# A change to a kernel

A Trainium2 kernel in Tile. Each change is traced through the code before it is run; then its result is given, and at the end why.

## The inputs

From the reference program:

~~~python
D_MODEL = 2048
BATCH = 1
SEQ = 256
DEPTH = 1
GRID_W = 64
MEM_LEN = 256
Q_BLOCK = 128
ROPE_THETA = 10000.0
A_HEADS = 8
A_KV_HEADS = 2
A_GROUP = A_HEADS // A_KV_HEADS
A_HEAD_DIM = 128
A_WIDTH = A_HEADS * A_HEAD_DIM
B_HEADS = 8
B_Q_RANK = 512
B_KV_RANK = 512
B_NOPE = 128
B_ROPE = 64
B_V = 128
B_WIDTH = B_HEADS * B_V
MIX_WIDTH = A_WIDTH + B_WIDTH
COLS_QA = A_HEADS * A_HEAD_DIM
COLS_KA = A_KV_HEADS * A_HEAD_DIM
COLS_VA = A_KV_HEADS * A_HEAD_DIM
COLS_CQ = B_Q_RANK
COLS_CKV = B_KV_RANK
COLS_KR = B_ROPE
IN_COLS = COLS_QA + COLS_KA + COLS_VA + COLS_CQ + COLS_CKV + COLS_KR
SPLITS = (COLS_QA,
          COLS_QA + COLS_KA,
          COLS_QA + COLS_KA + COLS_VA,
          COLS_QA + COLS_KA + COLS_VA + COLS_CQ,
          COLS_QA + COLS_KA + COLS_VA + COLS_CQ + COLS_CKV)
MEM_HEADS = 4
MEM_HEAD_DIM = 128
MEM_WIDTH = MEM_HEADS * MEM_HEAD_DIM
D_FF = 4 * D_MODEL
ALPHA = (2.0 * DEPTH) ** 0.25
BETA = (8.0 * DEPTH) ** -0.25
LN_EPS = 1e-5
def setup_inputs(seed: int = 0) -> dict:
    key = jax.random.key(seed)
    ks = jax.random.split(key, 24)
    f32 = jnp.float32
    def w(k, fan_in, fan_out, scale=1.0):
        return jax.random.normal(k, (DEPTH, fan_in, fan_out), f32) * (fan_in ** -0.5) * scale
    def gain(k, n):
        return 1.0 + 0.02 * jax.random.normal(k, (DEPTH, n), f32)
    def bias(k, n):
        return 0.02 * jax.random.normal(k, (DEPTH, n), f32)
    return {
        "x": jax.random.normal(ks[0], (BATCH, SEQ, D_MODEL), f32),
        "mem": jax.random.normal(ks[1], (BATCH, MEM_LEN, D_MODEL), f32),
        "w_in": w(ks[2], D_MODEL, IN_COLS),
        "g_qa": gain(ks[3], A_HEAD_DIM),
        "g_ka": gain(ks[4], A_HEAD_DIM),
        "g_cq": gain(ks[5], B_Q_RANK),
        "w_uq": w(ks[6], B_Q_RANK, B_HEADS * (B_NOPE + B_ROPE)),
        "g_ckv": gain(ks[7], B_KV_RANK),
        "w_ukv": w(ks[8], B_KV_RANK, B_HEADS * (B_NOPE + B_V)),
        "w_out": w(ks[9], MIX_WIDTH, D_MODEL, BETA),
        "ln1_g": gain(ks[10], D_MODEL),
        "ln1_b": bias(ks[11], D_MODEL),
        "mem_ln_g": gain(ks[12], D_MODEL),
        "mem_ln_b": bias(ks[13], D_MODEL),
        "w_q_mem": w(ks[14], D_MODEL, MEM_WIDTH),
        "w_kv_mem": w(ks[15], D_MODEL, 2 * MEM_WIDTH),
        "w_o_mem": w(ks[16], MEM_WIDTH, D_MODEL, BETA),
        "ln2_g": gain(ks[17], D_MODEL),
        "ln2_b": bias(ks[18], D_MODEL),
        "w_mlp_in": w(ks[19], D_MODEL, D_FF, BETA),
        "w_mlp_out": w(ks[20], D_FF, D_MODEL, BETA),
        "ln3_g": gain(ks[21], D_MODEL),
        "ln3_b": bias(ks[22], D_MODEL),
    }
def setup_inputs(seed=0):
    import zlib
    import numpy as np
    out = dict(_drawn_inputs(seed))
    spreads = {}
    factors = {'g_qa': 8.0,
     'g_ka': 8.0,
     'g_cq': 8.0,
     'g_ckv': 8.0,
     'ln1_g': 2.848,
     'ln1_b': 2.895,
     'mem_ln_g': 8.0,
     'mem_ln_b': 26.151,
     'ln2_g': 7.607,
     'ln2_b': 7.651,
     'ln3_g': 7.657,
     'ln3_b': 7.822}
    for name, (base, spread) in spreads.items():
        noise = np.random.default_rng([zlib.crc32(name.encode()), seed]).standard_normal(out[name].shape)
        drawn = base * np.exp(spread * noise) if base else spread * noise
        out[name] = __import__('jax').numpy.asarray(drawn.astype(out[name].dtype))
    for name, factor in factors.items():
        out[name] = (out[name] * factor).astype(out[name].dtype)
    return out
~~~

## The kernel

This version passes the check below.

~~~python
from collections import deque
from contextlib import ExitStack
import numpy as np
import concourse.bass as bass
import concourse.tile as tile
from concourse import mybir
from concourse.masks import make_identity
from concourse._compat import with_exitstack
F32 = mybir.dt.float32
F32R = mybir.dt.float32r
BF16 = mybir.dt.bfloat16
AF = mybir.ActivationFunctionType
ALU = mybir.AluOpType
AX = mybir.AxisListType
P = 128
S = 256
D = 2048
KT = D // P
NB = S // P
DFF = 4 * D
HA, KVA, DH = 8, 2, 128
HB, ROPE = 8, 64
HM = 4
RANK = 512
ALPHA = 2.0 ** 0.25
LN_EPS = 1e-5
RMS_EPS = 1e-6
SC_A = float(DH) ** -0.5
SC_B = float(DH + ROPE) ** -0.5
CH = 16
NCH = DFF // P // CH
@with_exitstack
def encoder_kernel(ctx: ExitStack, tc: tile.TileContext, t, out):
    nc = tc.nc
    const = ctx.enter_context(tc.tile_pool(name="const", bufs=1))
    big = ctx.enter_context(tc.tile_pool(name="big", bufs=3))
    rawp = ctx.enter_context(tc.tile_pool(name="rawp", bufs=3))
    wsp = ctx.enter_context(tc.tile_pool(name="wsp", bufs=4))
    midp = ctx.enter_context(tc.tile_pool(name="midp", bufs=1))
    resp = ctx.enter_context(tc.tile_pool(name="resp", bufs=2))
    tmp = ctx.enter_context(tc.tile_pool(name="tmp", bufs=7))
    ptp = ctx.enter_context(tc.tile_pool(name="ptp", bufs=2))
    small = ctx.enter_context(tc.tile_pool(name="small", bufs=6))
    psA = ctx.enter_context(tc.tile_pool(name="psA", bufs=4, space=bass.MemoryType.PSUM))
    psT = ctx.enter_context(tc.tile_pool(name="psT", bufs=4, space=bass.MemoryType.PSUM))
    ident = const.tile([P, P], F32, name="ident")
    make_identity(nc, ident)
    mhalf = const.tile([P, 8], F32, name="mhalf")
    nc.gpsimd.memset(mhalf, -0.5)
    def f(ap):
        return ap.bitcast(F32)
    def acc_tile():
        return psA.tile([P, 512], F32, tag="acc", name="acc")
    def att_tile():
        return psT.tile([P, 512], F32, tag="att", name="att")
    def tmp_tile():
        return tmp.tile([P, 512], F32, tag="tmp", name="tmp")
    def raw_tile():
        return rawp.tile([P, 2048], F32, tag="raw", name="raw")
    def pin(ins, pinned):
        return tc.keep_in_program_order(ins) if pinned else ins
    def split(hi, lo, src, scale=None, pinned=False):
        if scale is None:
            pin(nc.scalar.activation(hi, src, AF.Copy), pinned)
            return pin(nc.vector.tensor_tensor(out=lo, in0=src, in1=f(hi), op=ALU.subtract), pinned)
        else:
            nc.scalar.activation(hi, src, AF.Copy, scale=scale)
            nc.vector.scalar_tensor_tensor(
                out=lo, in0=src, scalar=scale, in1=f(hi), op0=ALU.mult, op1=ALU.subtract)
    def rsqrt(src, n, scale, eps):
        v = small.tile([P, 8], F32, tag="rs_v", name="rs_v")
        nc.vector.tensor_scalar(out=v[:, :n], in0=src, scalar1=scale, scalar2=eps,
                                op0=ALU.mult, op1=ALU.add)
        r = small.tile([P, 8], F32, tag="rs_r", name="rs_r")
        nc.gpsimd.tensor_tensor(out=r[:, :n], in0=v[:, :n], in1=mhalf[:, :n], op=ALU.pow)
        return r[:, :n]
    side = deque()
    def pump(n=1):
        for _ in range(n):
            if side:
                side.popleft()()
    ones = const.tile([P, P], BF16, name="ones")
    nc.vector.memset(ones, 1.0)
    def busy(n):
        ps = acc_tile()
        for _ in range(n):
            tc.keep_in_program_order(
                nc.tensor.matmul(ps, ones, ones[:, None, :].broadcast_to([P, 4, P]),
                                 start=True, stop=True))
    busy(8)
    class Stream:
        def __init__(self, ap, fine=0, beside=1):
            self.ap, self.n, self.fine, self.beside, self.pinned = ap, 0, fine, beside, False
        def next(self, hi=None, lo=None):
            u, h = divmod(self.n, 2)
            size = self.ap.shape[2]
            w = size // 2
            if h == 0:
                self.raw = raw_tile()
            g = w // 2 if u < self.fine else w
            if u < self.fine:
                for i, o in enumerate(range(h * w, h * w + w, g)):
                    self.before(4 * u + 2 * h + i)
                    nc.sync.dma_start(self.raw[:, o:o + g], self.ap[u][:, o:o + g])
            elif h == 0:
                nc.sync.dma_start(self.raw[:, :size], self.ap[u])
            self.n += 1
            if hi is None:
                hi = wsp.tile([P, 1024], F32R, tag="w_hi", name="w_hi")
                lo = wsp.tile([P, 1024], F32R, tag="w_lo", name="w_lo")
            for o in range(0, w, g):
                split(hi[:, o:o + g], lo[:, o:o + g], self.raw[:, h * w + o:h * w + o + g],
                      pinned=self.pinned)
            pump(self.beside)
            return hi[:, :w], lo[:, :w]
    def mm3(ps, ah, al, bh, bl, start, stop):
        nc.tensor.matmul(ps, ah, bh, start=start, stop=False)
        nc.tensor.matmul(ps, ah, bl, start=False, stop=False)
        nc.tensor.matmul(ps, al, bh, start=False, stop=stop)
    def proj_tokens(stream, xt, nk, cols, before=None, by_block=None, wide=None, tiles=None):
        ps = [(tiles or acc_tile)() for _ in range(NB + bool(by_block))]
        parts, k = [], 0
        while k < nk:
            if before is not None:
                before(k)
            hi, lo = stream.next() if wide is None else wide(k)
            kk = hi.shape[1] // cols
            hi = hi.rearrange("p (k c) -> p k c", c=cols)
            lo = lo.rearrange("p (k c) -> p k c", c=cols)
            parts.append([(k + j, hi[:, j, :], lo[:, j, :]) for j in range(kk)])
            k += kk
            if not by_block:
                tokens_mm(ps, xt, parts.pop(), nk, 0, cols, range(NB))
        if by_block:
            half = cols // 2
            pieces = [(0, 0, cols, ps[0]), (1, 0, half, ps[1]), (1, half, half, ps[2])]
            for b, c, w, p_ in pieces:
                for part in parts:
                    tokens_mm({b: p_}, xt, part, nk, c, w, [b])
        else:
            pieces = [(b, 0, cols, ps[b]) for b in range(NB)]
        return pieces if by_block is not None else ps
    def tokens_mm(ps, xt, part, nk, c, w, blocks):
        for k, hi, lo in part:
            for b in blocks:
                o = b * P
                mm3(ps[b][:, :w], xt[:, k, o:o + P], xt[:, k, S + o:S + o + P],
                    hi[:, c:c + w], lo[:, c:c + w], k == 0, k == nk - 1)
    def cols_mm(ps, hi, lo, xt, k, nk):
        nc.tensor.matmul(ps, hi, xt[:, k, 0:S], start=k == 0, stop=False)
        nc.tensor.matmul(ps, hi, xt[:, k, S:2 * S], start=False, stop=False)
        nc.tensor.matmul(ps, lo, xt[:, k, 0:S], start=False, stop=k == nk - 1)
    def cols_wide(outs, hi, lo, xt, k, nk):
        def his():
            for i, ps in enumerate(outs):
                nc.tensor.matmul(ps, hi[:, i * P:(i + 1) * P], xt[:, k, :],
                                 start=k == 0, stop=k == nk - 1)
        def los():
            for i, ps in enumerate(outs):
                nc.tensor.matmul(ps[:, 0:S], lo[:, i * P:(i + 1) * P], xt[:, k, 0:S],
                                 start=False, stop=False)
        for part in ((los, his) if k == nk - 1 else (his, los)):
            part()
    def transpose_split(dst, src, k0, b, nk=4, width=P):
        ps = att_tile()
        for j in range(nk):
            nc.tensor.transpose(ps[:, j * P:(j + 1) * P], src[:, j * P:(j + 1) * P], ident)
        o = b * P
        v = ps[:, :nk * P].rearrange("p (k c) -> p k c", c=P)
        split(dst[:, k0:k0 + nk, o:o + P], dst[:, k0:k0 + nk, S + o:S + o + P], v)
    tab_a = resp.tile([P, D], F32, tag="res", name="tab_a")
    tab_b = resp.tile([P, D], F32, tag="res", name="tab_b")
    gcq, gckv = tab_a[:, 0:512], tab_a[:, 512:1024]
    tab = tab_a[:, 1024:2048].rearrange("p (i b c) -> p i b c", i=4, b=NB)
    cs_n, gr = tab_b[:, 0:512], tab_b[:, 512:1024]
    krt = tab_b[:, 1536:1792].rearrange("p (i b c) -> p i b c", i=2, b=NB)
    qrt = const.tile([P, 2, S], F32, name="qrt")
    gbt = const.tile([P, 3, 2, KT], F32, name="gbt")
    xt_t = big.tile([P, KT * 512], F32R, tag="big", name="xt")
    xt = xt_t.rearrange("p (k c) -> p k c", c=512)
    x_raw = big.tile([P, 8192], F32, tag="big", name="x_raw")
    def load_x(k):
        n = 1 if k < 2 else 0 if k % 2 else 2
        if not n:
            return
        src = x_raw[:, k * S:(k + n) * S]
        nc.sync.dma_start(src, t["xT"][k // 4][:, (k % 4) * S:(k % 4 + n) * S])
        split(xt[:, k:k + n, 0:S], xt[:, k:k + n, S:2 * S], src.rearrange("p (k c) -> p k c", c=S))
    def load_tables():
        nc.sync.dma_start(cs_n, t["rope_a"])
        nc.sync.dma_start(gr, t["g_qk"].partition_broadcast(P))
        nc.sync.dma_start(krt, t["rope_kr"])
        for i in range(4):
            cs = cs_n[:, (i % 2) * 256:(i % 2) * 256 + 256].rearrange("p (b d) -> p b d", b=NB)
            g = gr[:, i * DH:(i + 1) * DH]
            for b in range(NB):
                nc.gpsimd.tensor_tensor(out=tab[:, i, b, :], in0=cs[:, b, :], in1=g, op=ALU.mult)
    def load_more():
        nc.sync.dma_start(gckv, t["g_ckv"].partition_broadcast(P))
        nc.sync.dma_start(gcq, t["g_cq"].partition_broadcast(P))
        nc.sync.dma_start(qrt, t["rope_qr"])
        nc.sync.dma_start(gbt, t["norm_rows"])
    attA = big.tile([P, 8192], F32R, tag="big", name="attA")
    qa = attA[:, 0:4096].rearrange("p (h c) -> p h c", c=512)
    ka = attA[:, 4096:5120].rearrange("p (h c) -> p h c", c=512)
    va = attA[:, 5120:6144].rearrange("p (s c) -> p s c", c=512)
    cq = attA[:, 6144:8192].rearrange("p (k c) -> p k c", c=512)
    ckv = midp.tile([P, 2048], F32R, tag="mid", name="ckv").rearrange("p (k c) -> p k c", c=512)
    kr = const.tile([P, 1024], F32R, name="kr").rearrange("p (e c) -> p e c", c=512)
    def latent(stream, g, dst):
        ps = proj_tokens(stream, xt, KT, RANK)
        for b in range(NB):
            sq = tmp_tile()
            ss = small.tile([P, 1], F32, tag="ss", name="ss")
            nc.scalar.activation(sq, ps[b], AF.Square, accum_out=ss)
            r = rsqrt(ss, 1, 1.0 / RANK, RMS_EPS)
            cn = tmp_tile()
            nc.vector.scalar_tensor_tensor(out=cn, in0=ps[b], scalar=r, in1=g,
                                           op0=ALU.mult, op1=ALU.mult)
            transpose_split(dst, cn, 0, b)
    def qk_heads(ps, b, nh, tc_, ts_, dst, h0, sc=1.0):
        w = nh * DH
        v = ps[:, :w].rearrange("p (h c) -> p h c", c=DH)
        sq = tmp_tile()
        nc.scalar.activation(sq[:, :w], ps[:, :w], AF.Square)
        ss = small.tile([P, 4], F32, tag="ssq", name="ssq")
        nc.vector.reduce_sum(ss[:, :nh], sq[:, :w].rearrange("p (h c) -> p h c", c=DH), axis=AX.X)
        r = rsqrt(ss[:, :nh], nh, 1.0 / (DH * sc * sc), RMS_EPS / (sc * sc))
        H = DH // 2
        a = tmp_tile()
        av = a[:, :w].rearrange("p (h c) -> p h c", c=DH)
        c = tmp_tile()
        cv = c[:, :w].rearrange("p (h c) -> p h c", c=DH)
        def bc(x):
            return x[:, None, :].broadcast_to([P, nh, x.shape[1]])
        nc.vector.tensor_tensor(out=av, in0=v, in1=bc(tc_), op=ALU.mult)
        for i in range(2):
            j = 1 - i
            nc.vector.tensor_tensor(out=cv[:, :, i * H:(i + 1) * H], in0=v[:, :, j * H:(j + 1) * H],
                                    in1=bc(ts_[:, i * H:(i + 1) * H]), op=ALU.mult)
        nc.gpsimd.tensor_tensor(out=a[:, :w], in0=a[:, :w], in1=c[:, :w], op=ALU.add)
        nc.vector.tensor_tensor(out=av, in0=av, in1=r[:, :, None].broadcast_to([P, nh, DH]),
                                op=ALU.mult)
        transpose_split(dst, a, h0, b, nk=nh)
    class Heads:
        def __init__(self):
            self.live = []
        def step(self, head=None):
            if head is not None:
                self.live.append(head)
            self.live = [g for g in reversed(self.live) if next(g, "end") != "end"][::-1]
        def finish(self):
            while self.live:
                self.step()
    def attention(terms, v_of, ot, kt):
        yield from values((yield from softmax(terms)), v_of, ot, kt)
    def softmax(terms, pt=None):
        s = att_tile()
        sv = s.rearrange("p (b c) -> p b c", c=S)
        for b in range(NB):
            o = b * P
            for i, (q, k) in enumerate(terms):
                mm3(sv[:, b, :], q[:, o:o + P], q[:, S + o:S + o + P], k[:, 0:S], k[:, S:2 * S],
                    i == 0, i == len(terms) - 1)
        nm = small.tile([P, NB], F32, tag="nm", name="nm")
        nc.vector.tensor_reduce(out=nm, in_=sv, axis=AX.X, op=ALU.max, negate=True)
        e = tmp_tile()
        ev = e.rearrange("p (b c) -> p b c", c=S)
        z = small.tile([P, NB], F32, tag="z", name="z")
        for b in range(NB):
            nc.scalar.activation(ev[:, b, :], sv[:, b, :], AF.Exp, bias=nm[:, b:b + 1],
                                 accum_out=z[:, b:b + 1])
        rz = small.tile([P, NB], F32, tag="rz", name="rz")
        nc.vector.reciprocal(rz, z)
        for b in range(NB):
            nc.vector.tensor_scalar(out=ev[:, b, :], in0=ev[:, b, :], scalar1=rz[:, b:b + 1],
                                    scalar2=None, op0=ALU.mult)
        yield
        pp = att_tile()
        for b in range(NB):
            for st in range(NB):
                nc.tensor.transpose(pp[:, st * S + b * P:st * S + b * P + P],
                                    ev[:, b, st * P:(st + 1) * P], ident)
        if pt is None:
            pt = ptp.tile([P, 1024], F32R, tag="pt", name="pt")
        split(pt[:, 0:512], pt[:, 512:1024], pp)
        yield
        return pt
    def values(pt, v_of, ot, kt):
        op = att_tile()
        for st in range(NB):
            vh, vl = v_of(st)
            nc.tensor.matmul(op[:, :S], vh, pt[:, st * S:(st + 1) * S], start=st == 0, stop=False)
            nc.tensor.matmul(op[:, :S], vh, pt[:, 512 + st * S:512 + (st + 1) * S],
                             start=False, stop=False)
            nc.tensor.matmul(op[:, :S], vl, pt[:, st * S:(st + 1) * S], start=False,
                             stop=st == NB - 1)
        split(ot[:, kt, 0:S], ot[:, kt, S:2 * S], op[:, :S])
        yield
    ot_t = big.tile([P, 8192], F32R, tag="big", name="ot")
    ot = ot_t.rearrange("p (k c) -> p k c", c=512)
    attB = big.tile([P, 8192], F32R, tag="big", name="attB")
    vb = attB[:, 0:4096].rearrange("p (s l c) -> p s l c", s=NB, l=2)
    rot = attB[:, 4096:8192].rearrange("p (n c) -> p n c", c=512)
    s_b = Stream(t["w_b"])
    qr_w = {}
    def mla_cols(hi, lo, xt_):
        ps = acc_tile()[:, :S]
        for k in range(4):
            c = slice(k * P, (k + 1) * P)
            cols_mm(ps, hi[:, c], lo[:, c], xt_, k, 4)
        return ps
    def mla_proj(p):
        if p % 2 == 0:
            qr_w["w"] = s_b.next()
        hi, lo = qr_w["w"]
        o = (p % 2) * 512
        ps = mla_cols(hi[:, o:o + 512], lo[:, o:o + 512], cq)
        tt = tmp_tile()
        sw, a = tt[:, 0:S], tt[:, S:2 * S]
        nc.scalar.activation(sw[0:64], ps[64:128], AF.Copy)
        nc.scalar.activation(sw[64:128], ps[0:64], AF.Copy)
        nc.vector.tensor_tensor(out=a, in0=ps, in1=qrt[:, 0, :], op=ALU.mult)
        nc.gpsimd.tensor_tensor(out=sw, in0=sw, in1=qrt[:, 1, :], op=ALU.mult)
        nc.vector.tensor_tensor(out=a, in0=a, in1=sw, op=ALU.add)
        dst = rot[:, 6 + p % 2, :]
        split(dst[:, 0:S], dst[:, S:2 * S], a)
        for i, (xt_, sc) in enumerate(((cq, SC_B), (ckv, None))):
            hi, lo = s_b.next()
            for j in range(2):
                ps = mla_cols(hi[:, j * 512:(j + 1) * 512], lo[:, j * 512:(j + 1) * 512], xt_)
                dst = rot[:, i * 3 + (2 * p + j) % 3, :]
                split(dst[:, 0:S], dst[:, S:2 * S], ps, sc)
    def mla_head(h):
        return attention([(rot[:, h % 3, :], rot[:, 3 + h % 3, :]),
                   (rot[:, 6 + (h // 2) % 2, :], kr[:, h % 2, :])],
                  lambda st: (vb[:, st, 0, h * P:(h + 1) * P], vb[:, st, 1, h * P:(h + 1) * P]),
                  ot, 8 + h)
    def gqa_head(h):
        g = h // (HA // KVA)
        return attention([(qa[:, h, :], ka[:, g, :])],
                  lambda st: (va[:, st, g * P:(g + 1) * P], va[:, st, 256 + g * P:256 + (g + 1) * P]),
                  ot, h)
    def q_group(g4, before=None, fine=0):
        stream = Stream(t["w_qa"][g4 * 4:g4 * 4 + 4], fine)
        stream.before = load_x
        ps = proj_tokens(stream, xt, KT, 512, before)
        for b in range(NB):
            qk_heads(ps[b], b, 4, tab[:, 0, b, :], tab[:, 1, b, :], qa, g4 * 4, SC_A)
    def prologue(k):
        if k == 14:
            load_tables()
    q_group(0, prologue, 4)
    ps = proj_tokens(Stream(t["w_ka"]), xt, KT, KVA * DH)
    for b in range(NB):
        qk_heads(ps[b], b, KVA, tab[:, 2, b, :], tab[:, 3, b, :], ka, 0)
    load_more()
    ps = proj_tokens(Stream(t["w_vkr"]), xt, KT, KVA * DH + ROPE)
    for b in range(NB):
        split(va[:, b, 0:256], va[:, b, 256:512], ps[b][:, 0:256])
        krn = tmp_tile()
        v = ps[b][:, 256:256 + ROPE]
        a, c, e = krn[:, 0:64], krn[:, 64:128], krn[:, 256:512]
        nc.vector.tensor_tensor(out=a, in0=v, in1=krt[:, 0, b, :], op=ALU.mult)
        for i in range(2):
            j = 1 - i
            nc.vector.tensor_tensor(out=c[:, i * 32:(i + 1) * 32], in0=v[:, j * 32:(j + 1) * 32],
                                    in1=krt[:, 1, b, i * 32:(i + 1) * 32], op=ALU.mult)
        nc.gpsimd.memset(e, 0.0)
        for par in range(2):
            dst = e[:, par * P:(par + 1) * P].rearrange("p (i g c) -> p i g c", g=2, c=32)
            nc.vector.tensor_tensor(
                out=dst[:, :, par, :], in0=a.rearrange("p (i c) -> p i c", c=32),
                in1=c.rearrange("p (i c) -> p i c", c=32), op=ALU.add)
        transpose_split(kr, e, 0, b, nk=2)
    heads = Heads()
    for h in range(4):
        heads.step(gqa_head(h))
    heads.finish()
    q_group(1)
    for h in range(4, HA):
        heads.step(gqa_head(h))
    heads.finish()
    latent(Stream(t["w_ckv"]), gckv, ckv)
    latent(Stream(t["w_cq"]), gcq, cq)
    res = [resp.tile([P, D], F32, tag="res", name=f"res{b}") for b in range(NB)]
    for b in range(NB):
        nc.sync.dma_start(res[b], t["x"][b * P:(b + 1) * P, :])
    s_out = Stream(t["w_out"])
    def out_part1(n):
        ps = proj_tokens(s_out, ot, 8, 512)
        for b in range(NB):
            r = res[b][:, n * 512:(n + 1) * 512]
            nc.vector.scalar_tensor_tensor(out=r, in0=r, scalar=ALPHA, in1=ps[b],
                                           op0=ALU.mult, op1=ALU.add)
    s_vb = Stream(t["w_vb"])
    for n in range(2):
        ps = proj_tokens(s_vb, ckv, RANK // P, 512)
        for b in range(NB):
            split(vb[:, b, 0, n * 512:(n + 1) * 512], vb[:, b, 1, n * 512:(n + 1) * 512], ps[b])
    mla_proj(0)
    for p in range(4):
        heads.step(mla_head(2 * p))
        heads.step(mla_head(2 * p + 1))
        if p == 3:
            heads.finish()
        if p < 3:
            mla_proj(p + 1)
        out_part1(p)
    def stats_tile():
        return [small.tile([P, 5, 6], F32, tag="bn", name="bn"), 0]
    def stats(st, x):
        nc.vector.bn_stats(st[0][:, st[1], :], x)
        st[1] += 1
    def moments(st):
        mv = small.tile([P, 2], F32, tag="mv", name="mv")
        nc.vector.bn_aggr(mv, st[0][:, :st[1], :])
        return mv[:, 0:1], rsqrt(mv[:, 1:2], 1, 1.0, LN_EPS)
    def res_chunk(b, n):
        return res[b][:, n * 512:(n + 1) * 512]
    def norm_transposed(x, sts, i, dst, vec=False, before=None):
        mom = [moments(sts[b]) for b in range(NB)]
        ahead = []
        def scale(n):
            if before is not None:
                before(n)
            for b in range(NB):
                mu, r = mom[b]
                ins = nc.vector.tensor_scalar(out=x(b, n), in0=x(b, n), scalar1=mu, scalar2=r,
                                              op0=ALU.subtract, op1=ALU.mult)
                if n and ahead:
                    tc.add_manual_dep(ins.ins, ahead[0], mybir.DependencyInfo(
                        mybir.DependencyClass.NoSync, mybir.DependencyReason.DATA))
            if vec and not n:
                ahead.append(ins.ins.name)
        def turn(k, n=2):
            ps, y = att_tile(), tmp_tile()
            for j in range(n):
                for b in range(NB):
                    o = j * S + b * P
                    nc.tensor.transpose(ps[:, o:o + P],
                                        x(b, k // 4)[:, (k % 4 + j) * P:(k % 4 + j + 1) * P], ident)
                o = slice(j * S, (j + 1) * S)
                g, c = gbt[:, i, 0, k + j:k + j + 1], gbt[:, i, 1, k + j:k + j + 1]
                if j == 1 and vec:
                    nc.vector.tensor_scalar(out=y[:, o], in0=ps[:, o], scalar1=g, scalar2=c,
                                            op0=ALU.mult, op1=ALU.add)
                else:
                    nc.scalar.activation(y[:, o], ps[:, o], AF.Identity, scale=g, bias=c)
            ins = split(dst[:, k:k + n, 0:S], dst[:, k:k + n, S:2 * S],
                        y[:, :n * S].rearrange("p (j c) -> p j c", j=n))
        pieces = [lambda: scale(0)]
        for n in range(4):
            pieces.append(lambda n=n: turn(4 * n))
            if n < 3:
                pieces.append(lambda n=n: scale(n + 1))
            pieces.append(lambda n=n: turn(4 * n + 2))
        return pieces
    def residual(name):
        rows = {}
        def load(n):
            for w in "gb":
                rows[w] = tmp_tile()
                nc.sync.dma_start(rows[w], t[f"{name}_{w}"][n * 512:(n + 1) * 512].partition_broadcast(P))
        def step(n, w, b):
            r = res[b][:, n * 512:(n + 1) * 512]
            nc.vector.tensor_tensor(out=r, in0=r, in1=rows[w], op=ALU.mult if w == "g" else ALU.add)
        def first(n):
            load(n)
            step(n, "g", 0)
        pieces = []
        for n in range(4):
            pieces.append(lambda n=n: first(n))
            pieces += [lambda n=n, w=w, b=b: step(n, w, b) for w, b in (("g", 1), ("b", 0), ("b", 1))]
        return pieces
    def big3(name):
        return big.tile([P, 8192], F32R, tag="big", name=name).rearrange("p (k c) -> p k c", c=512)
    sts = [stats_tile() for _ in range(NB)]
    ot2 = ot[:, 8:16, :]
    def out_part2(n):
        ps = proj_tokens(s_out, ot2, 8, 512, by_block=n == 3)
        for b, c, w, p_ in ps:
            r = res[b][:, n * 512 + c:n * 512 + c + w]
            nc.vector.tensor_tensor(out=r, in0=r, in1=p_[:, :w], op=ALU.add)
            stats(sts[b], r)
    def mem_chunk(b, n):
        m = tmp_tile()
        nc.sync.dma_start(m, t["mem"][b * P:(b + 1) * P, n * 512:(n + 1) * 512])
        return m
    memt = big3("memt")
    msts = [stats_tile() for _ in range(NB)]
    for n in range(4):
        for b in range(NB):
            stats(msts[b], mem_chunk(b, n))
    mem = [[None] * 4 for _ in range(NB)]
    def mem_load(n):
        for b in range(NB):
            mem[b][n] = mem_chunk(b, n)
    side.extend(norm_transposed(lambda b, n: mem[b][n], msts, 0, memt, before=mem_load))
    for n in range(4):
        out_part2(n)
    km = midp.tile([P, 2048], F32R, tag="mid", name="km").rearrange("p (h c) -> p h c", c=512)
    s_km = Stream(t["w_km"])
    def mem_k(h):
        ps = acc_tile()[:, :S]
        for half in range(2):
            hi, lo = s_km.next()
            for j in range(8):
                c = slice(j * P, (j + 1) * P)
                cols_mm(ps, hi[:, c], lo[:, c], memt, half * 8 + j, KT)
        split(km[:, h, 0:S], km[:, h, S:2 * S], ps)
    x1t = big3("x1t")
    side.extend(norm_transposed(res_chunk, sts, 1, x1t))
    attC = big.tile([P, 8192], F32R, tag="big", name="attC")
    vm = attC[:, 0:2048].rearrange("p (s l c) -> p s l c", s=NB, l=2)
    qm = attC[:, 2048:4096].rearrange("p (h c) -> p h c", c=512)
    om = attC[:, 4096:6144].rearrange("p (h c) -> p h c", c=512)
    def together(nexts, xt_, mm, outs):
        n = len(outs)
        for k in range(0, KT, 8 // n):
            hi, lo = nexts(k)
            for j in range(8 // n):
                for i in range(n):
                    c = slice((j * n + i) * P, (j * n + i + 1) * P)
                    mm(outs[i], hi[:, c], lo[:, c], xt_, k + j, KT)
    s_qm = Stream(t["w_qm"], beside=2)
    wide0 = []
    def mem_q(g):
        outs = [acc_tile()[:, :S] for _ in range(2)]
        together(lambda k: s_qm.next(), x1t, cols_mm, outs)
        for j in range(2):
            h = 2 * g + j
            split(qm[:, h, 0:S], qm[:, h, S:2 * S], outs[j], SC_A)
    def mem_scores(h):
        pt = attC[:, 6144 + (h - 2) * 1024:6144 + (h - 1) * 1024] if h >= 2 else None
        return softmax([(qm[:, h, :], km[:, h, :])], pt)
    def mem_values(h, pt):
        return values(pt, lambda st: (vm[:, st, 0, h * P:(h + 1) * P], vm[:, st, 1, h * P:(h + 1) * P]),
               om, h)
    s_km.beside = 2
    for h in range(HM):
        mem_k(h)
    pump(len(side))
    side.extend(residual("ln1"))
    mem_q(0)
    mem_q(1)
    s_mi0 = Stream(t["w_mi"][0:4], beside=0)
    wide_0 = big.tile([P, 8192], F32R, tag="big", name="wide_0").rearrange("p (u l c) -> p u l c", l=2, c=1024)
    side.extend([lambda u=u: s_mi0.next(wide_0[:, u, 0, :], wide_0[:, u, 1, :]) for u in range(4)])
    probs = [None] * HM
    def mem_weights(h):
        probs[h] = yield from mem_scores(h)
    for h in range(HM):
        heads.step(mem_weights(h))
    heads.finish()
    ps = proj_tokens(Stream(t["w_vm"]), memt, KT, 512)
    for b in range(NB):
        split(vm[:, b, 0, :], vm[:, b, 1, :], ps[b])
    for h in range(HM):
        for _ in mem_values(h, probs[h]):
            pass
    pump(len(side))
    sts = [stats_tile() for _ in range(NB)]
    s_om = Stream(t["w_om"])
    for n in range(4):
        ps = proj_tokens(s_om, om, HM, 512, by_block=n == 3)
        for b, c, w, p_ in ps:
            r = res[b][:, n * 512 + c:n * 512 + c + w]
            nc.vector.scalar_tensor_tensor(out=r, in0=r, scalar=ALPHA, in1=p_[:, :w],
                                           op0=ALU.mult, op1=ALU.add)
            stats(sts[b], r)
    x2t = big3("x2t")
    s_mi0.pinned = True
    w_mi0 = [(wide_0[:, u, 0, :], wide_0[:, u, 1, :]) for u in range(4)]
    for i, piece in enumerate(norm_transposed(res_chunk, sts, 2, x2t, vec=True)):
        piece()
        if i in (5, 7, 9, 11):
            w_mi0.append(s_mi0.next())
    s_in, s_mo = Stream(t["w_mi"][4:]), Stream(t["w_mo"])
    sts = [stats_tile() for _ in range(NB)]
    def hidden(ps, ht, j):
        tt = tmp_tile()
        lo, h = tt[:, 0:S], tt[:, S:2 * S]
        nc.scalar.activation(lo, ps[:, S:2 * S], AF.Copy)
        nc.vector.tensor_tensor(out=h, in0=ps[:, 0:S], in1=lo, op=ALU.add)
        nc.vector.scalar_tensor_tensor(out=lo, in0=h, scalar=0.0, in1=h, op0=ALU.max, op1=ALU.mult)
        split(ht[:, j, 0:S], ht[:, j, S:2 * S], lo)
    def last_weights(k):
        hi, lo = wide_w[0][:, k * 512:(k + 2) * 512], wide_w[1][:, k * 512:(k + 2) * 512]
        u, h = divmod(k, 4)
        if h == 0:
            wide_w[2] = raw_tile()
            nc.sync.dma_start(wide_w[2], t["w_mo"][s_mo.ap.shape[0] - 4 + u])
        split(hi, lo, wide_w[2][:, h * 512:(h + 2) * 512])
        return hi, lo
    G = 4
    def hidden_group(nexts, tiles, ht, j0):
        outs = [tiles() for _ in range(G)]
        for k in range(0, KT, 2):
            hi, lo = nexts(k)
            for i in range(2):
                cols_wide(outs, hi[:, i * G * P:(i + 1) * G * P], lo[:, i * G * P:(i + 1) * G * P],
                          x2t, k + i, KT)
        for i in range(G):
            hidden(outs[i], ht, j0 + i)
    for c in range(NCH):
        ht = big3(f"ht{c}")
        for g in range(CH // G):
            first = c == 0 and g == 0
            hidden_group((lambda k: w_mi0[k // 2]) if first else (lambda k: s_in.next()),
                         att_tile if g % 2 else acc_tile, ht, g * G)
            if first:
                side.extend(residual("ln2"))
        for n in range(4):
            tiles = att_tile if n >= 2 else acc_tile
            if c == NCH - 1 and n == 3:
                wide_w = [big.tile([P, 8192], F32R, tag="big", name=f"w{i}") for i in range(2)] + [None]
                ps = proj_tokens(None, ht, CH, 512, by_block=True, wide=last_weights, tiles=tiles)
            else:
                ps = proj_tokens(s_mo, ht, CH, 512, by_block=False, tiles=tiles)
            for b, o, w, p_ in ps:
                r = res[b][:, n * 512 + o:n * 512 + o + w]
                if c == 0:
                    nc.vector.scalar_tensor_tensor(out=r, in0=r, scalar=ALPHA, in1=p_[:, :w],
                                                   op0=ALU.mult, op1=ALU.add)
                else:
                    nc.vector.tensor_tensor(out=r, in0=r, in1=p_[:, :w], op=ALU.add)
                if c == NCH - 1:
                    stats(sts[b], r)
    g3, b3 = raw_tile(), raw_tile()
    nc.sync.dma_start(g3, t["ln3_g"].partition_broadcast(P))
    nc.sync.dma_start(b3, t["ln3_b"].partition_broadcast(P))
    for b in range(NB):
        mu, r = moments(sts[b])
        cols = [slice(o, o + w) for o, w in
                ((0, 512), (512, 512), (1024, 512), (1536, 256), (1792, 256))]
        def shift(c):
            pin(nc.vector.scalar_tensor_tensor(
                out=res[b][:, c], in0=res[b][:, c], scalar=mu, in1=g3[:, c],
                op0=ALU.subtract, op1=ALU.mult), True)
        shift(cols[0])
        for i, c in enumerate(cols):
            if i + 1 < len(cols):
                shift(cols[i + 1])
            pin(nc.vector.scalar_tensor_tensor(
                out=res[b][:, c], in0=res[b][:, c], scalar=r, in1=b3[:, c],
                op0=ALU.mult, op1=ALU.add), True)
            nc.sync.dma_start(out[b * P:(b + 1) * P, c], res[b][:, c])
def _rows(w, kt, cols):
    k, n = w.shape
    u = w.reshape(k // (kt * P), kt, P, n // cols, cols)
    return np.ascontiguousarray(u.transpose(3, 0, 2, 1, 4)).reshape(-1, P, kt * cols)
def _pairs(w, d):
    s = w.shape[:-1]
    return np.swapaxes(w.reshape(*s, -1, d // 2, 2), -1, -2).reshape(*s, -1)
def _angles(rot):
    f32 = np.float32
    row = np.repeat(np.arange(S // 64, dtype=f32), 64)
    col = np.tile(np.arange(64, dtype=f32), S // 64)
    q = rot // 4
    inv = f32(10000.0) ** (-np.arange(q, dtype=f32) / f32(q))
    return np.concatenate([row[:, None] * inv, col[:, None] * inv], axis=-1).astype(f32)
def _layout(i):
    f32 = np.float32
    a = {}
    x = np.asarray(i["x"])[0]
    a["x"] = x
    a["xT"] = np.ascontiguousarray(x.T.reshape(4, 4, P, S).transpose(0, 2, 1, 3)).reshape(4, P, 4 * S)
    a["mem"] = np.asarray(i["mem"])[0]
    w = np.asarray(i["w_in"])[0]
    qa, ka, va, cq, ckv, kr = np.split(w, np.cumsum([1024, 256, 256, 512, 512]), axis=1)
    a["w_qa"] = _rows(_pairs(qa, DH), 4, 512)
    a["w_ka"] = _rows(_pairs(ka, DH), 8, 256)
    a["w_vkr"] = _rows(np.concatenate([va, _pairs(kr, ROPE)], axis=1), 4, 320)
    a["w_cq"] = _rows(cq, 4, 512)
    a["w_ckv"] = _rows(ckv, 4, 512)
    gains = []
    for n in ("g_qa", "g_ka"):
        g = _pairs(np.asarray(i[n])[0], DH)
        gains += [g, g[DH // 2:], g[:DH // 2]]
    a["g_qk"] = np.concatenate(gains)
    a["g_cq"], a["g_ckv"] = np.asarray(i["g_cq"])[0], np.asarray(i["g_ckv"])[0]
    uq = np.asarray(i["w_uq"])[0].reshape(RANK, HB, DH + ROPE)
    ukv = np.asarray(i["w_ukv"])[0].reshape(RANK, HB, 2 * DH)
    def cols(m):
        return m.reshape(4, P, P).transpose(1, 0, 2).reshape(P, 512)
    halves = []
    for p in range(4):
        if p % 2 == 0:
            for pp in (p, p + 1):
                r = _pairs(uq[:, 2 * pp:2 * pp + 2, DH:], ROPE).reshape(RANK, 2, 2, 32)
                halves.append(cols(np.ascontiguousarray(r.transpose(0, 2, 1, 3)).reshape(RANK, P)))
        halves += [cols(uq[:, 2 * p + j, :DH]) for j in range(2)]
        halves += [cols(ukv[:, 2 * p + j, :DH]) for j in range(2)]
    a["w_b"] = np.ascontiguousarray(
        np.stack(halves).reshape(5, 4, P, 512).transpose(0, 2, 1, 3)).reshape(5, P, 2048)
    a["w_vb"] = _rows(np.ascontiguousarray(ukv[:, :, DH:]).reshape(RANK, HB * DH), 4, 512)
    wo = np.asarray(i["w_out"])[0]
    a["w_out"] = np.concatenate([_rows(wo[:1024], 4, 512), _rows(wo[1024:], 4, 512)])
    kv = np.asarray(i["w_kv_mem"])[0]
    a["w_km"] = _rows(kv[:, :512], 16, P)
    a["w_vm"] = _rows(kv[:, 512:], 4, 512)
    a["w_qm"] = _rows(np.asarray(i["w_q_mem"])[0], 8, 256)
    a["w_om"] = _rows(np.asarray(i["w_o_mem"])[0], 4, 512)
    mi = np.asarray(i["w_mlp_in"])[0]
    a["w_mi"] = _rows(mi, 4, 512)
    mo = np.asarray(i["w_mlp_out"])[0]
    a["w_mo"] = np.concatenate([_rows(mo[c * CH * P:(c + 1) * CH * P], 4, 512) for c in range(NCH)])
    for n in ("ln1", "ln2", "ln3", "mem_ln"):
        for s in "gb":
            a[f"{n}_{s}"] = np.asarray(i[f"{n}_{s}"])[0]
    a["norm_rows"] = np.ascontiguousarray(np.stack(
        [[a[f"{n}_{s}"].reshape(KT, P) for s in "gb"] for n in ("mem_ln", "ln1", "ln2")]
    ).transpose(3, 0, 1, 2))
    ang = _angles(DH)
    c, s = np.cos(ang).astype(f32), np.sin(ang).astype(f32)
    cc, ss = np.concatenate([c, c], 1), np.concatenate([-s, s], 1)
    def nat(m):
        return np.ascontiguousarray(m.reshape(NB, P, -1).transpose(1, 0, 2)).reshape(P, -1)
    a["rope_a"] = np.concatenate([nat(cc), nat(ss)], axis=1)
    ang = _angles(ROPE)
    c, s = np.cos(ang).astype(f32), np.sin(ang).astype(f32)
    cc, ss = np.concatenate([c, c], 1), np.concatenate([-s, s], 1)
    a["rope_kr"] = np.concatenate([nat(cc), nat(ss)], axis=1).reshape(P, 2, NB, ROPE)
    ct, st = c.T, s.T
    a["rope_qr"] = np.ascontiguousarray(
        np.stack([np.concatenate([ct] * 4), np.concatenate([-st, -st, st, st])], axis=1))
    a["rope_qr"] = (a["rope_qr"] * f32(SC_B)).astype(f32)
    return a
def kernel(**inputs):
    import concourse.bacc as bacc
    from concourse.bass_utils import run_bass_kernel_spmd
    nc = bacc.Bacc("TRN2", target_bir_lowering=False, num_devices=1)
    arrays, aps = {}, {}
    for name, v in _layout(inputs).items():
        v = np.ascontiguousarray(v)
        arrays[f"in_{name}"] = v
        aps[name] = nc.dram_tensor(f"in_{name}", v.shape, mybir.dt.from_np(v.dtype),
                                   kind="ExternalInput").ap()
    out = nc.dram_tensor("out_y", (S, D), F32, kind="ExternalOutput").ap()
    with tile.TileContext(nc, schedule_with_timeline_sim=True) as tc:
        encoder_kernel(tc, aps, out)
    r = run_bass_kernel_spmd(nc, [arrays], core_ids=[0])
    return r.results[0]["out_y"].reshape(1, S, D)
~~~

## The check

Each version is built for the chip and then run in the instruction-level simulator with its race detector on. The run must end, and the outputs must be finite and agree with the reference within bounds. A version can fail by a data race, a semaphore race, a deadlock, NaN or inf, wrong values, a read of memory that it has not written, or a refusal by the build. The simulator fills memory that was never written with NaN and refuses most reads of bytes that still belong to an earlier tile. Tile gives a tile its slot at its first write; tiles of one tag take their slots in the order in which the code first writes them, while other ready work may be reordered; a deadlock over slots is found when the kernel is built.

## Change 1, to the kernel above

~~~diff
--- before.py
+++ after.py
@@ -36,11 +36,12 @@
     big = ctx.enter_context(tc.tile_pool(name="big", bufs=3))
     rawp = ctx.enter_context(tc.tile_pool(name="rawp", bufs=3))
     wsp = ctx.enter_context(tc.tile_pool(name="wsp", bufs=4))
-    midp = ctx.enter_context(tc.tile_pool(name="midp", bufs=1))
     resp = ctx.enter_context(tc.tile_pool(name="resp", bufs=2))
     tmp = ctx.enter_context(tc.tile_pool(name="tmp", bufs=7))
-    ptp = ctx.enter_context(tc.tile_pool(name="ptp", bufs=2))
     small = ctx.enter_context(tc.tile_pool(name="small", bufs=6))
+    early = ExitStack()
+    midp = early.enter_context(tc.tile_pool(name="midp", bufs=1))
+    ptp = early.enter_context(tc.tile_pool(name="ptp", bufs=2))
     psA = ctx.enter_context(tc.tile_pool(name="psA", bufs=4, space=bass.MemoryType.PSUM))
     psT = ctx.enter_context(tc.tile_pool(name="psT", bufs=4, space=bass.MemoryType.PSUM))
     ident = const.tile([P, P], F32, name="ident")
@@ -576,56 +577,163 @@
         piece()
         if i in (5, 7, 9, 11):
             w_mi0.append(s_mi0.next())
-    s_in, s_mo = Stream(t["w_mi"][4:]), Stream(t["w_mo"])
+    early.close()
+    raw2 = ctx.enter_context(tc.tile_pool(name="raw2", bufs=2))
+    s_in = Stream(t["w_mi"][4:])
     sts = [stats_tile() for _ in range(NB)]
-    def hidden(ps, ht, j):
+    ht = big3("ht")
+    hx = big.tile([P, 8192], F32R, tag="big", name="hx")
+    sums_h = hx[:, 0:4096].rearrange("p (u l c) -> p u l c", l=2, c=512)
+    sums_w = [f(hx[:, o:o + 2048]) for o in (4096, 6144)]
+    def square(ps):
         tt = tmp_tile()
         lo, h = tt[:, 0:S], tt[:, S:2 * S]
         nc.scalar.activation(lo, ps[:, S:2 * S], AF.Copy)
         nc.vector.tensor_tensor(out=h, in0=ps[:, 0:S], in1=lo, op=ALU.add)
         nc.vector.scalar_tensor_tensor(out=lo, in0=h, scalar=0.0, in1=h, op0=ALU.max, op1=ALU.mult)
-        split(ht[:, j, 0:S], ht[:, j, S:2 * S], lo)
+        return lo
+    def hidden(ps, j):
+        r = []
+        for i in range(2):
+            r.append(square(ps[i]))
+            split(ht[:, j + i, 0:S], ht[:, j + i, S:2 * S], r[i])
+        if strassen(j // 2):
+            (a11, a21), (a12, a22) = [(x[:, 0:P], x[:, P:S]) for x in r]
+            s = tmp_tile()
+            s1, s2, s3, s4 = [s[:, o:o + P] for o in range(0, 4 * P, P)]
+            for o, a, b, op in ((s1, a21, a22, ALU.subtract), (s3, a11, a21, ALU.subtract),
+                                (s2, s1, a11, ALU.subtract), (s4, a12, s2, ALU.add)):
+                nc.vector.tensor_tensor(out=o, in0=a, in1=b, op=op)
+            split(sums_h[:, j // 4, 0, :], sums_h[:, j // 4, 1, :], s)
+    def strassen(p):
+        return p % 2 == 1
     def last_weights(k):
         hi, lo = wide_w[0][:, k * 512:(k + 2) * 512], wide_w[1][:, k * 512:(k + 2) * 512]
         u, h = divmod(k, 4)
         if h == 0:
             wide_w[2] = raw_tile()
-            nc.sync.dma_start(wide_w[2], t["w_mo"][s_mo.ap.shape[0] - 4 + u])
+            nc.sync.dma_start(wide_w[2], t["w_ml"][4 + u])
         split(hi, lo, wide_w[2][:, h * 512:(h + 2) * 512])
         return hi, lo
     G = 4
-    def hidden_group(nexts, tiles, ht, j0):
+    def hidden_group(nexts, tiles, j0):
         outs = [tiles() for _ in range(G)]
         for k in range(0, KT, 2):
             hi, lo = nexts(k)
             for i in range(2):
                 cols_wide(outs, hi[:, i * G * P:(i + 1) * G * P], lo[:, i * G * P:(i + 1) * G * P],
                           x2t, k + i, KT)
-        for i in range(G):
-            hidden(outs[i], ht, j0 + i)
+        for i in range(0, G, 2):
+            hidden(outs[i:i + 2], j0 + i)
+    units = [(c, q, p) for c in range(NCH) for q in range(2) for p in range(CH // 2)
+             if not (c == NCH - 1 and q == 1)]
+    loaded = deque()
+    def load_unit():
+        if not units:
+            return
+        c, q, p = units.pop(0)
+        seven = strassen(p)
+        raw = raw_tile() if seven else raw2.tile([P, 2048], F32, tag="raw2", name="raw2")
+        nc.sync.dma_start(raw, t["w_mo"][(c * 2 + q) * (CH // 2) + p])
+        s = None
+        if seven:
+            s = sums_w[p // 2 % 2]
+            b12, b22, b21 = [raw[:, o:o + 512] for o in (0, 1024, 1536)]
+            def add(out, a, b):
+                nc.gpsimd.tensor_tensor(out=out, in0=a, in1=b, op=ALU.add)
+            add(s[:, 0:512], raw[:, 512:1024], b12)
+            add(s[:, 1024:1536], s[:, 0:512], b22)
+            add(s[:, 512:1024], b22, b12)
+            add(s[:, 1536:2048], s[:, 1024:1536], b21)
+        loaded.append((raw, s))
+    def part(src):
+        w = src.shape[1]
+        hi = wsp.tile([P, 1024], F32R, tag="w_hi", name="w_hi")
+        lo = wsp.tile([P, 1024], F32R, tag="w_lo", name="w_lo")
+        split(hi[:, :w], lo[:, :w], src)
+        pump()
+        return [(hi[:, o:o + 512], lo[:, o:o + 512]) for o in range(0, w, 512)]
+    def pair_product(c, q):
+        x11, x12, x21, x22 = [acc_tile() for _ in range(4)]
+        p1, p5, p6, p7 = [att_tile() for _ in range(4)]
+        n = CH // 2
+        for p in range(n):
+            load_unit()
+            raw, s = loaded.popleft()
+            k = 2 * p
+            def a(k_, b):
+                return ht[:, k_, b * P:(b + 1) * P], ht[:, k_, S + b * P:S + (b + 1) * P]
+            def sm(i):
+                return (sums_h[:, p // 2, 0, i * P:(i + 1) * P], sums_h[:, p // 2, 1, i * P:(i + 1) * P])
+            if strassen(p):
+                first, last = p == 1, p == n - 1
+                for src, todo in ((raw[:, 512:1536], ((p1, a(k, 0), first), (x12, sm(3), False))),
+                                  (raw[:, 1536:2048], ((x11, a(k + 1, 0), False),)),
+                                  (s[:, 0:1024], ((p5, sm(0), first), (p7, sm(2), first))),
+                                  (s[:, 1024:2048], ((p6, sm(1), first), (x21, a(k + 1, 1), False)))):
+                    for (hi, lo), (ps, (ah, al), start) in zip(part(src), todo):
+                        mm3(ps, ah, al, hi, lo, start, last)
+            else:
+                for i in range(2):
+                    w = part(raw[:, i * 1024:(i + 1) * 1024])
+                    for (hi, lo), to in zip(w, ((x12, x22), (x11, x21)) if i == 0 else ((x12, x22), (x11, x21))[::1]):
+                        for b in range(2):
+                            ah, al = a(k + i, b)
+                            mm3(to[b], ah, al, hi, lo, p == 0 and i == 0, to[b] is x22 and p == n - 2 and i == 1)
+        cols = [slice((2 * q + i) * 512, (2 * q + i + 1) * 512) for i in range(2)]
+        r11, r12, r21, r22 = [res[b][:, cc] for b in range(NB) for cc in cols]
+        def first_add(r, ps):
+            if c == 0:
+                nc.vector.scalar_tensor_tensor(out=r, in0=r, scalar=ALPHA, in1=ps,
+                                               op0=ALU.mult, op1=ALU.add)
+            else:
+                nc.vector.tensor_tensor(out=r, in0=r, in1=ps, op=ALU.add)
+        def add(o, x, y, op=ALU.add, eng=nc.vector):
+            eng.tensor_tensor(out=o, in0=x, in1=y, op=op)
+        rest = nc.gpsimd if q == 1 else nc.vector
+        first_add(r22, x22)
+        m1 = tmp_tile()
+        nc.scalar.activation(m1, p1, AF.Copy)
+        first_add(r12, x12)
+        first_add(r11, x11)
+        add(r12, r12, p5)
+        add(r22, r22, p5)
+        u3 = tmp_tile()
+        u2 = tmp_tile()
+        add(u2, m1, p6)
+        add(u3, u2, p7)
+        first_add(r21, x21)
+        add(r11, r11, m1, eng=rest)
+        add(r12, r12, u2, ALU.subtract, rest)
+        add(r21, r21, u3, eng=rest)
+        add(r22, r22, u3, ALU.subtract, rest)
+        if c == NCH - 1:
+            for b, r in ((0, r11), (0, r12), (1, r21), (1, r22)):
+                stats(sts[b], r)
     for c in range(NCH):
-        ht = big3(f"ht{c}")
         for g in range(CH // G):
             first = c == 0 and g == 0
+            if g == CH // G - 1:
+                load_unit()
+                load_unit()
             hidden_group((lambda k: w_mi0[k // 2]) if first else (lambda k: s_in.next()),
-                         att_tile if g % 2 else acc_tile, ht, g * G)
+                         att_tile if g % 2 else acc_tile, g * G)
             if first:
                 side.extend(residual("ln2"))
-        for n in range(4):
-            tiles = att_tile if n >= 2 else acc_tile
-            if c == NCH - 1 and n == 3:
-                wide_w = [big.tile([P, 8192], F32R, tag="big", name=f"w{i}") for i in range(2)] + [None]
-                ps = proj_tokens(None, ht, CH, 512, by_block=True, wide=last_weights, tiles=tiles)
-            else:
-                ps = proj_tokens(s_mo, ht, CH, 512, by_block=False, tiles=tiles)
-            for b, o, w, p_ in ps:
-                r = res[b][:, n * 512 + o:n * 512 + o + w]
-                if c == 0:
-                    nc.vector.scalar_tensor_tensor(out=r, in0=r, scalar=ALPHA, in1=p_[:, :w],
-                                                   op0=ALU.mult, op1=ALU.add)
+        for q in range(2):
+            if c < NCH - 1 or q == 0:
+                pair_product(c, q)
+                continue
+            s_ml = Stream(t["w_ml"])
+            for n in (2, 3):
+                if n == 3:
+                    wide_w = [big.tile([P, 8192], F32R, tag="big", name=f"w{i}") for i in range(2)] + [None]
+                    ps = proj_tokens(None, ht, CH, 512, by_block=True, wide=last_weights, tiles=att_tile)
                 else:
+                    ps = proj_tokens(s_ml, ht, CH, 512, by_block=False, tiles=acc_tile)
+                for b, o, w, p_ in ps:
+                    r = res[b][:, n * 512 + o:n * 512 + o + w]
                     nc.vector.tensor_tensor(out=r, in0=r, in1=p_[:, :w], op=ALU.add)
-                if c == NCH - 1:
                     stats(sts[b], r)
     g3, b3 = raw_tile(), raw_tile()
     nc.sync.dma_start(g3, t["ln3_g"].partition_broadcast(P))
@@ -705,7 +813,11 @@
     mi = np.asarray(i["w_mlp_in"])[0]
     a["w_mi"] = _rows(mi, 4, 512)
     mo = np.asarray(i["w_mlp_out"])[0]
-    a["w_mo"] = np.concatenate([_rows(mo[c * CH * P:(c + 1) * CH * P], 4, 512) for c in range(NCH)])
+    m = mo.reshape(NCH, CH // 2, 2, P, 2, 2, 512)
+    order = [m[:, :, i, :, :, j, :] for i, j in ((0, 1), (0, 0), (1, 1), (1, 0))]
+    m = np.stack(order, axis=4).transpose(0, 3, 1, 2, 4, 5).reshape(NCH * CH, P, 2048)
+    a["w_mo"] = m[:-CH // 2]
+    a["w_ml"] = _rows(mo[-CH * P:, 1024:], 4, 512)
     for n in ("ln1", "ln2", "ln3", "mem_ln"):
         for s in "gb":
             a[f"{n}_{s}"] = np.asarray(i[f"{n}_{s}"])[0]
~~~

### Trace

1. The diff, hunk by hunk.
- Pools: `midp` and `ptp` move into `early`, opened after `small`. `early.close()` follows the ln2 pieces, then `raw2` opens with bufs=2.
- `big`: one `ht` and one `hx` replace the per-chunk `ht{c}`. `hx` holds `sums_h` (4096 columns) and two `sums_w` areas of 2048.
- `hidden` takes two PSUM tiles and forms s1 to s4 for odd pairs.
- `load_unit`, `loaded` and `units` are new. Raw units go to tag `raw` (bufs 3) for odd p and to `raw2` (bufs 2) for even p.
- `part` takes `wsp` tiles (bufs 4). `pair_product` uses 4 `acc` and 4 `att` banks and updates `res`.
- Main loop: two `load_unit()` calls at g == 3. The last half-chunk goes through `w_ml`.
- Layout: new `w_mo`, and `w_ml`.

2. Pools. `midp` is 8 KiB and `ptp` 2 x 4 KiB, so 16 KiB is given back. `raw2` takes 2 x 8 KiB = 16 KiB. The other pools keep their sizes. `km` (mid) and the `pt` tiles are last read in the memory-attention scores and values, before `early.close()`. The peak does not grow.

3. Layout. `mo.reshape(4, 8, 2, P, 2, 2, 512)` has indices c, p, i, row, q, j, col. The stack gives (4,8,P,2,4,512) and the transpose gives (c,q,p,P,4,512), so unit (c*2+q)*8+p matches the index in `load_unit`. The order (0,1),(0,0),(1,1),(1,0) means b12, b11, b22, b21 at 0, 512, 1024, 1536, as the slices read them. `-CH // 2` is -8, which leaves 56 units, and `units` has 64 - 8 = 56. `w_ml` has 8 units: 0-3 for n=2 and 4-7 for n=3, matching `t["w_ml"][4 + u]`.

4. Algebra. The code has s1=a21-a22, s2=s1-a11, s3=a11-a21, s4=a12+s2; t1=b11+b12, t2=t1+b22, t3=b22+b12, t4=t2+b21.
- r12 gets s4·b22 + s1·t1 - a11·b11 - s2·t2. The b22 terms leave -s2·t1, and s1·t1 - s2·t1 = a11·t1, so the sum is a11·b12 + a12·b22.
- u3 = a11·b11 + s2·t2 + s3·t3 = a21·b11 - a22·t2. Adding a22·t4 gives a21·b11 + a22·b21.
- r22 gets s1·t1 - u3 = a21·b12 + a22·b22.
- r11 is a11·b11 + a12·b21.

The identity holds. `sums_h[:, j // 4]` for j = 2,6,10,14 gives 0..3, matching `p // 2` for p = 1,3,5,7.

5. PSUM flags. x11..x22 start at p=0, i=0. p1, p5, p6, p7 start at p=1. Each owns a full bank, so no `start` clears another group's bits. x22 stops at p=6, i=1, and the rest stop at p=7. Eight tiles fill eight banks, released by the copy of p1 and the adds after the loop. `add(u2, m1, p6)` has one PSUM input. The gpsimd adds take `res`, `m1`, `u2`, `u3`, all SBUF, so that engine's PSUM ban is kept.

6. `big` slots. At c=0, g=0 the live tiles are x2t, wide_0 and `ht`. `hx` is first written by `split(sums_h...)` at j=2, after every matmul of that group has been written in code. Does `hx` wait on something behind it? It waits only on the last reads of wide_0, which precede it. At the end, w0 and w1 take the slots of x2t and `hx`, both finished by then. This closes.

7. Statistics. Block 0 gets r11, r12, n=2 and n=3, 4 entries. Block 1 gets 2 + 1 + 2 = 5, within `[P, 5, 6]`.

8. Prefetch count. The two `load_unit()` calls sit under `if g == CH // G - 1:` with no condition on c.
- c=0, g=3 loads units 0,1. `pair_product` loads one and pops one, 16 times: loaded through 17, popped through 15. Units 16,17 remain.
- c=1, g=3 loads 18,19. Sixteen trips load 20..35 and pop 16..31. Units 32..35 remain.
- c=2, g=3 loads 36,37, which makes six outstanding.

Does the lead shrink anywhere? `if not units: return` acts only after unit 55, and c=2 ends at 53. The lead therefore grows by 2 per chunk.

9. Consequence for `sums_w` at c=1. Unit 17 (p=1) uses `sums_w[0]`. In `pair_product(1, 0)` at p=1, `load_unit()` takes unit 21 (p=5), with `p // 2 % 2` = 0. Its adds overwrite `sums_w[0]` before `loaded.popleft()` hands unit 17 to `part(s[:, 0:1024])`. In code order unit 17's products then use unit 21's sums. The values are finite and wrong if the kernel runs. In c=0 the same trip loads unit 3 into `sums_w[1]`, which is harmless.

10. Slots at c=1. Units 16 and 18 hold `raw2`. Unit 20 waits for unit 16, whose splits come next and do not depend on unit 20. Tag `raw` holds 17, 19, then 21: three slots. In g=3 of c=1 it holds 17 and 19 with one slot left for `s_in.next()`. Progress is slow but possible.

11. Slots at c=2. Before g=3, tag `raw` holds units 33 and 35, and `s_in` cycles through the third slot. At g=3, unit 36 asks for a third `raw2` tile (32 and 34 are held), and unit 37 takes the third `raw` slot. Now 33, 35 and 37 fill `raw`. `hidden_group` then calls `s_in.next()`, whose `self.raw = raw_tile()` needs a fourth slot at its DMA.
- Who frees one first? Unit 33 does, after its `part(...)` splits in `pair_product(2, 0)`, p=1.
- Those splits write `w_hi`/`w_lo` tiles, which come in the code after the `w_hi`/`w_lo` tiles of g=3's `s_in.next()`. Tiles of one tag are first written in code order.
- The g=3 tiles are filled by splitting the raw tile that has no slot.

Could reordering escape? Only if unit 33's splits overtook the g=3 `w_hi` tiles, which the tag order forbids. Units 35 and 37 stand behind the same tag order. The cycle is closed: raw slot, unit 33's splits, `w_hi` order, raw slot.

12. Weighing. The algebra, layout, flags, space and statistics hold. Two faults follow from the repeated prefetch: the overwritten `sums_w[0]` from c=1 on, and the slot cycle between tags `raw` and `w_hi` at c=2, g=3. The cycle stands on every schedule, and slot deadlocks are found while the kernel is built, before any value is computed. The forecast is a deadlock, with wrong values hidden behind it.

Verdict before the run: it deadlocks (chance of passing: 2 in 100).

### Result

The version deadlocked.

~~~text
DeadlockException: Deadlock detected!
Tile raw2_7809 (needed by I-7810, InstDMACopy from kernel.py::637) is waiting for a slot of tag 'raw2' (without tag= or offset=, a tile's tag is its name) of pool 'raw2' (bufs=2); all of that tag's slots are held by raw2_7030, raw2_7107.
Tile raw_7821 (needed by I-7822, InstDMACopy from kernel.py::107) is waiting for a slot of tag 'raw' (without tag= or offset=, a tile's tag is its name) of pool 'rawp' (bufs=3); all of that tag's slots are held by raw_7064, raw_7141, raw_7811.
If the tiles on a line above must be live at the same time, raise bufs= for their tag or give some of them another tag.
  line 853, in kernel: with tile.TileContext(nc, schedule_with_timeline_sim=True) as tc:
~~~

## Trying a fix

Step 11 found this. raw2_7809 is unit 36, behind units 32 and 34 (raw2_7030, raw2_7107); raw_7821 is the g=3 `s_in.next()` tile, behind units 33, 35 and 37 (raw_7064, raw_7141, raw_7811). The prefetch needs to happen once; step 9's overwrite goes with it.

~~~diff
--- before.py
+++ after.py
@@ -714,5 +714,5 @@
         for g in range(CH // G):
             first = c == 0 and g == 0
-            if g == CH // G - 1:
+            if c == 0 and g == CH // G - 1:
                 load_unit()
                 load_unit()
~~~

The lead now stays at two: units 16 and 17 cross into c=1, 32 and 33 into c=2, and 48 and 49 into c=3. A hidden phase then holds one `raw2` and one `raw` slot, leaving two for `s_in`. Consecutive odd units alternate between the `sums_w` areas. All 56 units are still loaded and popped. What remains is a hidden fault in numerics or in the later slots, which recounting does not show. Chance of passing: 90 in 100.

The patched version was refused by the build.

~~~text
DOES NOT COMPILE: [INTERNAL_ERROR] [NCC_INLA001] Unhandled exception with message: === BIR verification failed ===
Reason: Instruction output is consumed by FP32r matmult I-5107 but is not rounded to FP32r
Instruction: I-4845
Opcode: TensorTensor
Instruction Source: (TensorTensor: I-4845)Source Kernel "kernel:"File "kernel.py",line 643
Output index: 0
Argument AP:
Access Pattern: [[8192,128],[1,512]]
Offset: 4096
Memory Location: {hx_4239}@SB<0,89376>(128x32768)#Internal DebugInfo: <hx_4239||[128, 8192]>
[cut]
~~~

### A second try, on top of the first

The deadlock is gone; a fault that it hid now shows. Line 643 is the gpsimd add in `load_unit`. Offset 4096, 512 wide, is `s[:, 0:512]` of `sums_w[0]`, written as plain F32 through `f(...)`. The matmul I-5107 consumes the location `hx` as FP32r. In the code matmuls read only `sums_h` there; `part` splits `sums_w` first, so the verifier likely judges the whole tile. The change's shared F32R tile for both set this off. Rounding the adds would discard what `lo` should carry, so they need separate tiles. Making `hx` F32, holding `sums_w` and the two 2048-column even buffers, fills its 8192 columns; `sums_h`, 4096 F32R columns, takes the 16 KiB that `raw2` had.

~~~diff
--- before.py
+++ after.py
@@ -579,11 +579,13 @@
             w_mi0.append(s_mi0.next())
     early.close()
-    raw2 = ctx.enter_context(tc.tile_pool(name="raw2", bufs=2))
+    sump = ctx.enter_context(tc.tile_pool(name="sump", bufs=1))
     s_in = Stream(t["w_mi"][4:])
     sts = [stats_tile() for _ in range(NB)]
     ht = big3("ht")
-    hx = big.tile([P, 8192], F32R, tag="big", name="hx")
-    sums_h = hx[:, 0:4096].rearrange("p (u l c) -> p u l c", l=2, c=512)
-    sums_w = [f(hx[:, o:o + 2048]) for o in (4096, 6144)]
+    hx = big.tile([P, 8192], F32, tag="big", name="hx")
+    sums_t = sump.tile([P, 4096], F32R, tag="sums", name="sums")
+    sums_h = sums_t.rearrange("p (u l c) -> p u l c", l=2, c=512)
+    raw_even = [hx[:, o:o + 2048] for o in (0, 2048)]
+    sums_w = [hx[:, o:o + 2048] for o in (4096, 6144)]
     def square(ps):
         tt = tmp_tile()
@@ -634,5 +636,5 @@
         c, q, p = units.pop(0)
         seven = strassen(p)
-        raw = raw_tile() if seven else raw2.tile([P, 2048], F32, tag="raw2", name="raw2")
+        raw = raw_tile() if seven else raw_even[p // 2 % 2]
         nc.sync.dma_start(raw, t["w_mo"][(c * 2 + q) * (CH // 2) + p])
         s = None
~~~

No matmul reads `hx` any more, and `sums` is written only by splits with F32R outputs. Space is equal: 16 KiB after `early.close()`. With a lead of two, p=0, 2, 4, 6 alternate between the even areas, across halves and chunks too, so a load follows the last reads of its area. `hx` is now first written at g=3, after `ht` and after the last reads of `wide_0`. A further verifier refusal or a numeric fault stays possible. Chance of passing: 85 in 100.

The patched version passed the check.

The run confirms both patches together (not run on a chip). They cure the slot cycle for the check; the second was tested only on top of the first. That the verifier judges a whole tile stays likely, as the try put it. The patches give up the two fresh loads per chunk after c=0 and the pool `raw2`. An odd unit still keeps one `raw` slot through the hidden groups of c=1 to c=3. Stopping the loads at a chunk's end looks possible too.

## Why change 1 failed

The rule that decides the case is the stated one: tiles of one tag are first written in code order. A slot whose release stands behind a later `w_hi` tile cannot serve an earlier request whose own tile must be split into an earlier `w_hi` tile. Before the change each `Stream` loaded a raw tile and split it within its own calls, so no prefetched unit kept a `raw` slot through a hidden group.

The runs showed a second fault, a refusal by the build's verifier. Its rule is printed in the message: an instruction output that an FP32r matmul consumes must be rounded to FP32r. The gpsimd adds into `sums_w` write plain F32, and they shared the tile `hx` with `sums_h`, which matmuls read. No matmul reads `sums_w` itself, since `part` splits it first, so the refusal likely goes by tile and not by columns. Before the change, the tiles that the FP32r matmuls read were written by `split`, whose outputs are F32R.

On a chip. The build stops while the instructions are being ordered, so no program exists and nothing reaches a chip.

The trace in hindsight. The forecast of a deadlock was right. Steps 8 and 11 decided it, and their counts recount correctly. The link through `w_hi` is not named by the message and rests on the code and the tag-order rule; the first try, which changed only the prefetch, removed the deadlock, which fits it. Step 9's overwrite was not run. The patched version does not have it, because a lead of two loads at most unit p+2 before unit p is popped, while sharing an area needs p+4. Step 12 expected wrong values behind the deadlock. What the first try met there was another fault, which the trace had not looked for: the dtype in which each part of `hx` is written and read.

To carry over. When a change prefetches through a queue inside an outer loop, count loads minus pops over one whole outer trip, carry the remainder to the next, and compare the held tiles with `bufs` of each tag, including slots another stream needs from the same tag. When it packs several buffers into one tile, check the dtype of each writer too: keep plain F32 writes like these gpsimd adds out of a tile that FP32r matmuls read.
